# A change to a kernel

A Trainium2 kernel in raw Bass. Each change is traced through the code before it is run; then its result is given, and at the end why.

## The inputs

From the reference program:

~~~python
D_MODEL = 2048
BATCH = 1
SEQ = 256
DEPTH = 4
N_MIXERS = 3
ROPE_THETA = 10000.0
EPS = 1e-6
NEG = -1e30
DA_QK_DIM = 128
DA_V_DIM = 2 * DA_QK_DIM
DA_HEADS = D_MODEL // DA_V_DIM
DA_WIDTH = DA_HEADS * DA_V_DIM
DA_QBLOCK = 128
DA_IN = 2 * DA_HEADS * DA_QK_DIM * 2 + DA_WIDTH + DA_WIDTH
SW_HEAD_DIM = 64
SW_Q_HEADS = D_MODEL // SW_HEAD_DIM
SW_KV_HEADS = SW_Q_HEADS // 8
SW_GROUP = SW_Q_HEADS // SW_KV_HEADS
SW_WIDTH = SW_Q_HEADS * SW_HEAD_DIM
WINDOW = 128
SW_IN = SW_WIDTH + 2 * SW_KV_HEADS * SW_HEAD_DIM + SW_WIDTH
ML_HEADS = 8
ML_V_DIM = D_MODEL // ML_HEADS
ML_QK_DIM = ML_V_DIM // 2
ML_WIDTH = ML_HEADS * ML_V_DIM
ML_CHUNK = 64
ML_IN = 2 * ML_HEADS * ML_QK_DIM + ML_WIDTH + ML_WIDTH + 2 * ML_HEADS + ML_WIDTH
N_A = (DEPTH + 2) // 3
N_B = (DEPTH + 1) // 3
N_C = DEPTH // 3
kernel_name = "hybrid_diffattn_swa_sink_mlstm_gated"
_drawn_inputs = setup_inputs
def setup_inputs(seed: int = 0) -> dict:
    key = jax.random.key(seed)
    ks = jax.random.split(key, 16)
    f32 = jnp.float32
    nrm = lambda k, shape, s: jax.random.normal(k, shape, f32) * s
    x = jax.random.normal(ks[0], (BATCH, SEQ, D_MODEL), f32)
    positions = jnp.broadcast_to(jnp.arange(SEQ, dtype=jnp.int32), (BATCH, SEQ))
    norm_g = 1.0 + nrm(ks[1], (DEPTH, D_MODEL), 0.02)
    final_g = 1.0 + nrm(ks[2], (D_MODEL,), 0.02)
    da_w_in = nrm(ks[3], (N_A, D_MODEL, DA_IN), D_MODEL ** -0.5)
    da_w_out = nrm(ks[4], (N_A, DA_WIDTH, D_MODEL), DA_WIDTH ** -0.5)
    da_lambda = nrm(ks[5], (N_A, 4, DA_QK_DIM), 0.1)
    da_subln_g = 1.0 + nrm(ks[6], (N_A, DA_V_DIM), 0.02)
    sw_w_in = nrm(ks[7], (N_B, D_MODEL, SW_IN), D_MODEL ** -0.5)
    sw_w_out = nrm(ks[8], (N_B, SW_WIDTH, D_MODEL), SW_WIDTH ** -0.5)
    sw_sinks = nrm(ks[9], (N_B, SW_Q_HEADS), 0.5)
    ml_w_in = nrm(ks[10], (N_C, D_MODEL, ML_IN), D_MODEL ** -0.5)
    ib = nrm(ks[11], (N_C, ML_HEADS), 0.1)
    fb = 3.0 + nrm(ks[12], (N_C, ML_HEADS), 0.5)
    ml_b_gates = jnp.concatenate([ib, fb], axis=-1)
    ml_w_out = nrm(ks[13], (N_C, ML_WIDTH, D_MODEL), ML_WIDTH ** -0.5)
    ml_norm_g = 1.0 + nrm(ks[14], (N_C, ML_V_DIM), 0.02)
    return {"x": x, "positions": positions, "norm_g": norm_g, "final_g": final_g,
            "da_w_in": da_w_in, "da_w_out": da_w_out, "da_lambda": da_lambda, "da_subln_g": da_subln_g,
            "sw_w_in": sw_w_in, "sw_w_out": sw_w_out, "sw_sinks": sw_sinks,
            "ml_w_in": ml_w_in, "ml_b_gates": ml_b_gates, "ml_w_out": ml_w_out, "ml_norm_g": ml_norm_g}
def setup_inputs(seed=0):
    import zlib
    import numpy as np
    out = dict(_drawn_inputs(seed))
    spreads = {}
    factors = {'final_g': 2.766, 'da_subln_g': 4.482, 'sw_sinks': 5.723, 'ml_norm_g': 8.0}
    for name, (base, spread) in spreads.items():
        noise = np.random.default_rng([zlib.crc32(name.encode()), seed]).standard_normal(out[name].shape)
        drawn = base * np.exp(spread * noise) if base else spread * noise
        out[name] = __import__('jax').numpy.asarray(drawn.astype(out[name].dtype))
    for name, factor in factors.items():
        out[name] = (out[name] * factor).astype(out[name].dtype)
    return out
~~~

## The kernel

This version passes the check below. Parts that the changes do not touch are left out, as marked.

~~~python
import math
from contextlib import ExitStack
import numpy as np
import concourse.bass as bass
from concourse import mybir
P = 128
F32 = mybir.dt.float32
F32R = mybir.dt.float32r
I32 = mybir.dt.int32
ALU = mybir.AluOpType
ACT = mybir.ActivationFunctionType
AX_X = mybir.AxisListType.X
D = 2048
S = 256
T = S // P
KC = D // P
JW = 512
PAIRS = KC // 2
RING = 8
# ... lines 20 to 25 left out
LAYERS = [("da", 0), ("sw", 0), ("ml", 0), ("da", 1)]
NL = len(LAYERS)
HEAD_JOBS = {"da": 0, "sw": 1, "ml": 0}
ITER_JOBS = {"da": 4, "sw": 2, "ml": 4}
ITER_EMPTIED_BY = {"da": ["act", "act", "dve", "dve"], "sw": ["act", "dve"], "ml": ["act", "dve", "act", "dve"]}
OUT_JOBS = D // JW
# ... lines 32 to 38 stand in the diff
SW = dict(kv_evac=3, sink_set=10, v_stage=14, k_T=5, k_hi=9, k_lo=(10, 13), q_evac=11, q_T=11, q_hi=(15, 16), q_lo=(15, 15, 17, 18),
          score=12, softmax=16, p_T=14, p_copy=18, pv=(17, 19, 21, 23), o_sum=(22, 24, 26, 28),
          sink=(20, 24), den=(22, 25), g_tanh=19, gate=20, g_scale=(23, 26), g_T=(22, 24),
          o_gate=(26, 28), o_hi=(27, 29), o_lo=(29, 30))
ML = dict(qk_evac=11, qk_T=15, qk_copy=19, score=(17, 18), decay=(18, 19), weigh=(21, 22),
# ... lines 44 to 51 stand in the diff
    "x_sq":      ((0, 0, 8), (0, 0, 8), (0, 0, 8), (0, 0, 8)),
    "roped":     ((0, 0, 0), (0, 4, 0), (2, 2, 0), (0, 0, 0)),
    "k_hi":      ((0, 0, 0), (0, 0, 0), (4, 0, 0), (0, 0, 0)),
    "sink_set":  ((0, 0, 0), (0, 0, 0), (0, 1, 0), (0, 0, 0)),
    "v_staged":  ((0, 0, 0), (0, 0, 0), (0, 1, 0), (0, 0, 0)),
    "split_hi":  ((0, 0, 0), (0, 0, 0), (0, 4, 0), (0, 0, 0)),
    "split_lo":  ((0, 0, 0), (0, 0, 0), (0, 2, 0), (0, 0, 0)),
    "neg_max":   ((0, 0, 0), (0, 4, 0), (0, 8, 0), (0, 0, 0)),
    "qk_hi":     ((0, 0, 0), (0, 4, 0), (0, 0, 0), (0, 2, 0)),
    "v_hi":      ((0, 0, 0), (0, 2, 0), (0, 1, 0), (0, 2, 0)),
# ... lines 62 to 67 stand in the diff
    "ot_lo":     ((0, 0, 0), (0, 2, 0), (0, 0, 0), (0, 2, 0)),
    "ot_done":   ((0, 0, 0), (0, 0, 0), (0, 2, 0), (0, 0, 0)),
    "p_whole":   ((0, 0, 0), (0, 0, 0), (0, 0, 0), (0, 2, 0)),
# ... lines 71 to 81 left out
KINDS = ("start", "da", "sw", "ml")
def _bases():
    kinds = ["start"] + [k for k, _ in LAYERS]
    out = {}
    for name, by_kind in COUNTS.items():
        at, n = {}, 0
        for l, kind in enumerate(kinds):
            at[l - 1] = n
            head, per, tail = by_kind[KINDS.index(kind)]
# ... lines 91 to 98 left out
def in_iter(l, name, i, n):
    head, per, _ = _counts(l, name)
    return i * per + (BASE[name][l] + head + n)
def in_out(l, name, n):
    head, per, _ = _counts(l, name)
    return BASE[name][l] + head + per * ITERS + n
def _jobs():
    first, loop, out, by = [], [], [], []
    for kind, _ in LAYERS:
# ... lines 108 to 114 left out
JOB0, LOOP0, OUT0, EMPTIED_BY = _jobs()
# ... lines 116 to 132 left out
        self.at, self.per = self.n, per
# ... lines 134 to 142 left out
class Place:
    def __init__(self, l, phase, i, idx):
        self.l, self.kind, self.phase, self.i, self.idx = l, LAYERS[l][0], phase, i, idx
        self.period = PAIRS * ITER_JOBS[self.kind]
        self.first = isinstance(i, int)
        self.start = l == 0 and phase == "iter" and self.first
    def due(self, when):
        if self.phase == "iter" and when == self.idx:
            return self.i
        if self.phase == "iter" and when == self.idx + self.period and not self.first:
            return self.i - 1
        if self.phase == "out" and when == self.idx + self.period:
            return ITERS - 1
# ... lines 156 to 164 stand in the diff
    for p in range(PAIRS * HEAD_JOBS[kind]):
        pair(Place(l, "head", None, p), JOB0[l], 0, 0, p)
    for j in range(nj):
        for p in range(PAIRS):
            pair(Place(l, "iter", 0, j * PAIRS + p), LOOP0[l] + j, 0, j, p)
    with eng.Fori(1, ITERS) as i:
        if own:
            own.enter(i, OWN_STEPS[who, kind])
        for j in range(nj):
            for p in range(PAIRS):
                pair(Place(l, "iter", i, j * PAIRS + p), LOOP0[l] + j, i, j, p)
# ... lines 176 to 180 left out
def build(nc, x, positions, norm_g, final_g, da_w_in, da_w_out, da_lambda, da_subln_g, sw_w_in, sw_w_out,
          sw_sinks, ml_w_in, ml_b_gates, ml_w_out, ml_norm_g, freqs, out):
    ctx = ExitStack()
    with ctx:
# ... lines 185 to 188 left out
        xres = sb("xres", [P, T, D])
        xt_hi, xt_lo = sb("xt_hi", [P, KC, S], F32R), sb("xt_lo", [P, KC, S], F32R)
# ... lines 191 to 195 left out
        qs, gs = (sb(n, [P, T, JW]) for n in ("qs", "gs"))
# ... lines 197 to 203 left out
        th = sb("th", [P, T, JW])
        scr = sb("scr", [P, 8, BLK])
        scr_flat = scr[:].rearrange("p a b -> p (a b)")
# ... lines 207 to 217 left out
        gcol = sb("gcol", [P, NL * KC + 6])
# ... lines 219 to 265 left out
        th_rows = th[:].rearrange("p t (c n) -> p (t c) n", c=2)
        def q_part(hi, b, a):
            at = 64 * (a if hi else 1 - a)
            return q_split[at:at + 64].rearrange("p (b c a) n -> p b a c n", b=2, a=2)[:, b, a]
# ... lines 270 to 273 left out
        vs_row, gs_row = scr_flat[0:8], gs[0:8].rearrange("p t n -> p (t n)")
        o_blocks = scr_flat[:, 4 * BLK:4 * BLK + T * JW].rearrange("p (t j n) -> p t j n", t=T, j=4)
        o_dram = nc.dram_tensor("o_turning", (P, T * JW), F32, kind="Internal").ap()
# ... lines 277 to 282 stand in the diff
        gate_rows = th[0:32, 0, 0:S]
        def bank(name):
            return ctx.enter_context(nc.psum_tensor(name, [P, 512], F32))
# ... lines 286 to 290 left out
        raw_full = [sem(f"raw_full{s}") for s in range(PAIRS)]
        raw_half = [sem(f"raw_half{s}") for s in range(PAIRS)]
# ... lines 293 to 296 left out
        full = {n: sem(n + "_full") for n in ("tp_0", "tp_1", "sc_0", "sc_1")}
        free = {n: sem(n + "_free") for n in ("tp_0", "tp_1", "sc_0", "sc_1")}
        sig = {n: sem(n) for n in COUNTS if n not in full}
# ... lines 300 to 305 left out
        x_in = [None] + [sem(f"x_in{n}") for n in range(1, OUT_JOBS)]
# ... lines 307 to 311 left out
        def wait_emptied(eng, l, j, i=0):
            who, value = emptied(l, j, i)
            eng.wait_ge(act_emptied if who == "act" else dve_emptied, value)
        def scale_col(l, c2):
# ... lines 316 to 321 stand in the diff
                cols = slice(JW * n, JW * n + JW)
                sp.dma_start(xres[:, :, cols], x[0, :, cols].rearrange("(t p) n -> p t n", p=P)).then_inc(x_in[n], 16)
            def load_first(w):
                for p in range(PAIRS):
# ... lines 326 to 331 left out
                    if p == 0:
                        sp.dma_start(raw[:, 0, :], rows_of[:, 0]).then_inc(first_in, 16)
                        load_x0(1)
                        sp.dma_start(raw[:, 1, :], rows_of[:, 1]).then_inc(raw_full[0], 16)
                        continue
                    sp.dma_start(raw[:, 2 * s:2 * s + 2, :], rows_of).then_inc(raw_full[s], 16)
            def load_x0(c):
                cols = slice(S * c, S * c + S)
                sp.dma_start(xres[:, :, cols], x[0, :, cols].rearrange("(t p) n -> p t n", p=P)).then_inc(x0_in[c], 16)
            load_x0(0)
            def load_small():
                def small(dst, src):
                    sp.dma_start(dst, src).then_inc(small_in, 16)
# ... lines 345 to 351 left out
            def move_o(l, i, idx):
                at = idx + PAIRS * ITER_JOBS[LAYERS[l][0]]
                if LAYERS[l][0] == "sw":
                    return
                if at == DA["o_write"]:
                    sp.wait_ge(sig["o_turned"], in_iter(l, "o_turned", i, 1))
                    for b in range(4):
                        sp.dma_start(o_rows[:, :, :, b, :], o_blocks[32 * b:32 * b + 32]).then_inc(sig["o_written"], 16)
# ... lines 360 to 365 stand in the diff
                    s = q % PAIRS
                    sp.wait_ge(pairs_done, PAIRS * (OUT0[l] - 1) + q + 1)
# ... lines 368 to 373 stand in the diff
            def load(w, col, J, pair_of=0, also=None):
                for p in range(PAIRS):
                    s = p
                    sp.wait_ge(pairs_done, PAIRS * J + p + 1 - PAIRS)
                    rows_of = w[P * 2 * p:P * 2 * p + 2 * P, :].rearrange("(k p) n -> p k n", p=P)
                    if pair_of:
                        half = JW // 2
                        for a, arrived in enumerate((raw_half, raw_full)):
                            sp.dma_start(raw[:, 2 * s:2 * s + 2, half * a:half * a + half],
                                         rows_of[:, :, bass.ds(col + pair_of * a, half)]).then_inc(arrived[s], 16)
                    else:
                        sp.dma_start(raw[:, 2 * s:2 * s + 2, :], rows_of[:, :, bass.ds(col, JW)])\
                          .then_inc(raw_full[s], 16)
                    if also:
                        also(p)
            for l, (kind, n) in enumerate(LAYERS):
                w_in = {"da": da_w_in, "sw": sw_w_in, "ml": ml_w_in}[kind][n]
                w_out = {"da": da_w_out, "sw": sw_w_out, "ml": ml_w_out}[kind][n]
# ... lines 392 to 414 stand in the diff
                load_out(w_out, l)
            for t in range(T):
                rows_t = slice(P * t, P * t + P)
                sp.wait_ge(y_ready, 3 * t + 1)
                sp.dma_start(out[0, rows_t, 0:JW], xres[:, t, 0:JW]).then_inc(stored, 16)
                sp.wait_ge(y_act, 2 * t + 1)
                sp.dma_start(out[0, rows_t, JW:2 * JW], xres[:, t, JW:2 * JW]).then_inc(stored, 16)
                sp.wait_ge(y_ready, 3 * t + 3)
                sp.dma_start(out[0, rows_t, 3 * JW:], qs[:, t, :]).then_inc(stored, 16)
            sp.wait_ge(stored, 16 * 4 * T)
        @block.gpsimd
        def _(pool):
# ... lines 427 to 454 left out
            for l in range(NL):
                pool.wait_ge(x_summed, l + 1)
                inverse_root(rstd[:], x_ms[:], x_sum[:], D).then_inc(rstd_ready, 1)
# ... lines 458 to 477 left out
            for t in range(T):
                pool.wait_ge(x_summed, NL + t + 1)
                pool.tensor_tensor(rstd[:, t:t + 1], x_ms[:, t:t + 1], half_pow[:, 0:1], ALU.pow).then_inc(rstd_ready, 1)
        @block.scalar
        def _(act):
# ... lines 483 to 487 left out
            def start_up(idx):
# ... lines 489 to 502 left out
                if idx == 30:
                    act.wait_ge(wg_in, 16)
                    act.activation(wg_hi, wg_raw[:], ACT.Copy).then_inc(tables, 1)
            def turned_hi(dst, b, name, index, cols):
                act.wait_ge(full[name], index + 1)
                for c2 in range(2):
                    src = tp[b][:, S * c2:S * c2 + S]
                    col = cols[c2]
                    act.activation(dst(2 * b + c2), src, ACT.Copy, scale=1.0 if col is None else col)\
                       .then_inc(sig["t_hi"], 1)
            def x_square(l, n, t):
                if l >= 0 or n or t:
                    act.wait_ge(sig["x_sq"], in_out(l, "x_sq", 2 * n + t))
# ... lines 516 to 518 left out
                act.activation(junk_x[:], xres[:, t, JW * n:JW * n + JW], ACT.Square,
                               accum_out=x_ss[:, t, n:n + 1]).then_inc(sig["x_sq"], 1)
            def x_squares(l, n):
                for t in range(T):
                    x_square(l, n, t)
# ... lines 524 to 535 stand in the diff
            act.wait_ge(free["sc_1"], 1)
            x_half_turned_hi(-1, 0, 0)
            def evac(l, J, i, b, dst, heads=None):
                act.wait_ge(pairs_done, PAIRS * (J + 1))
                act.wait_ge(rstd_ready, 2 * l + 2)
                for t in range(T):
# ... lines 542 to 544 left out
                    act.activation(dst[:, t], src, ACT.Copy, scale=rstd[:, t:t + 1]).then_inc(act_emptied, 1)
            def v_evac(l, J, i, b, dst, heads=None):
                act.wait_ge(pairs_done, PAIRS * (J + 1))
                act.wait_ge(rstd_ready, 2 * l + 2)
                for t in range(T):
# ... lines 550 to 552 left out
                    act.activation(dst[:, t], src, ACT.Copy, scale=rstd[:, t:t + 1]).then_inc(sig["v_hi"], 1)
            def tanh_half(l, J, i, b, dst):
                act.wait_ge(pairs_done, PAIRS * (J + 1))
# ... lines 556 to 560 left out
            def take(dst, name, b_ap, index):
                act.wait_ge(full[name], index + 1)
                act.activation(dst, b_ap, ACT.Copy).then_inc(free[name], 1)
            def exps(l, i, m, slot):
                scale = (128 if LAYERS[l][0] == "da" else 64) ** -0.5
                act.wait_ge(sig["neg_max"], in_iter(l, "neg_max", i, m + 1))
                for t in range(T):
                    cols = slice(0, P) if t == 0 else slice(P, BLK)
                    act.activation(scr[:, slot, cols], scr[:, slot, cols], ACT.Exp, bias=neg_max_t[:, slot, t:t + 1],
                                   scale=scale, accum_out=exp_sum[:, slot, t:t + 1]).then_inc(sig["exp_done"], 1)
            def squares(l, i, h, scale=None):
                ml = LAYERS[l][0] == "ml"
                act.wait_ge(full[f"sc_{h}"], in_iter(l, f"sc_{h}", i, 2 if ml else 3))
                if ml:
                    act.wait_ge(full[f"tp_{h}"], in_iter(l, f"tp_{h}", i, 2))
                for t in range(T):
# ... lines 577 to 579 left out
                    act.activation(junk_o[:], ml_values(h, t)[:, 0:S] if ml else sc[h][:, S * t:S * t + S], ACT.Square,
                                   scale=1.0 if scale is None else scale(h, t),
                                   accum_out=o_ss[:, h, t:t + 1]).then_inc(sig["ssq_done"], 1)
            def o_turned_hi(l, i):
                act.wait_ge(sig["o_moved"], in_iter(l, "o_moved", i, 16))
                for c in range(4):
                    dst = ot_hi[:, bass.ds(4 * i + c, 1), :].rearrange("p a (j n) -> p (a j) n", n=32)
                    act.activation(dst, o_chunk(c), ACT.Copy, scale=scale_col(l, c % 2)).then_inc(sig["t_hi"], 1)
            def side_da(w, l):
# ... lines 589 to 593 left out
                if (i := w.due(DA["q_copy"])) is not None:
                    for b in range(2):
                        act.wait_ge(full[f"tp_{b}"], in_iter(l, f"tp_{b}", i, 1))
                        act.activation(q1_hi[:, 2 * b:2 * b + 2, :], turned(b)[:, :, P:S], ACT.Copy).then_inc(sig["qk_hi"], 1)
                if (i := w.due(DA["k_evac"])) is not None:
                    evac(l, job(i, 1), i, 1 - par, ks)
                if (i := w.due(DA["k_copy"])) is not None:
                    for b in range(2):
                        act.wait_ge(full[f"tp_{b}"], in_iter(l, f"tp_{b}", i, 2))
                        act.activation(kT_hi[:, 2 * b:2 * b + 2, :], turned(b), ACT.Copy).then_inc(sig["qk_hi"], 1)
# ... lines 604 to 608 left out
                for h in range(2):
                    if (i := w.due(DA["p_copy"][h])) is not None:
                        act.wait_ge(full[f"tp_{h}"], in_iter(l, f"tp_{h}", i, 3))
                        act.activation(p_hi[:, h, :], tp[h][:, 0:BLK], ACT.Copy).then_inc(sig["p_hi"], 1)
# ... lines 613 to 619 left out
            def side_sw(w, l):
# ... lines 621 to 639 left out
                for h in range(8):
                    if (i := w.due(SW["softmax"] + h)) is not None:
                        exps(l, i, h, h)
                    if (i := w.due(SW["p_copy"] + h)) is not None:
# ... lines 644 to 647 left out
                        act.activation(sw_p_hi[g % 2][:, b, :], tp[b][:, 0:BLK], ACT.Copy).then_inc(sig["p_hi"], 1)
# ... lines 649 to 657 left out
            def side_sw_first(w, l):
# ... lines 659 to 665 left out
                for b in range(2):
                    if (i := w.due(SW["o_hi"][b])) is not None:
                        act.wait_ge(free[f"tp_{b}"], in_iter(l, f"tp_{b}", i, 6))
                        act.activation(ot_hi[:, bass.ds(4 * i + 2 * b, 2), :], th_rows[:, 2 * b:2 * b + 2, :], ACT.Copy)\
                           .then_inc(sig["t_hi"], 1)
            to_view = scr_flat[:, 4 * BLK:4 * BLK + T * JW].rearrange("p (t n) -> p t n", t=T)
            def side_ml(w, l):
# ... lines 673 to 675 left out
                if w.phase == "iter" and w.first:
# ... lines 677 to 688 left out
                    if w.idx == 17:
                        act.wait_ge(full["tp_1"], in_head(l, "tp_1", 3))
                        act.activation(exp_nm[:], tp[1][:, 0:16].rearrange("p (t h) -> p t h", t=T), ACT.Exp, scale=-1.0)\
                           .then_inc(free["tp_1"], 1)
# ... lines 693 to 698 left out
                if (i := w.due(ML["qk_copy"])) is not None:
                    act.wait_ge(full["tp_0"], in_iter(l, "tp_0", i, 1))
                    act.activation(ml_q_hi[:, 0:2, :], turned(0), ACT.Copy).then_inc(sig["qk_hi"], 1)
                    act.wait_ge(full["tp_1"], in_iter(l, "tp_1", i, 1))
                    act.activation(ml_k0_hi[:, 0:2, :], turned(1)[:, :, 0:P], ACT.Copy).then_inc(sig["qk_hi"], 1)
                for h in range(2):
                    if (i := w.due(ML["decay"][h])) is not None:
                        act.wait_ge(sig["decay_arg"], in_iter(l, "decay_arg", i, h + 1))
                        act.activation(scr[:, h, :], scr[:, h, :], ACT.Exp, scale=-1.0).then_inc(sig["exp_done"], 1)
                for h in range(2):
                    if (i := w.due(ML["weigh"][h])) is not None:
                        act.wait_ge(sig["p_whole"], in_iter(l, "p_whole", i, h + 1))
                        act.activation(p_hi[:, h, :], scr[:, 2 + h, :], ACT.Copy).then_inc(sig["p_hi"], 1)
# ... lines 712 to 717 left out
                if (i := w.due(ML["o_tanh"])) is not None:
                    act.wait_ge(pairs_done, PAIRS * (job(i, 2) + 1))
                    for t in range(T):
                        act.activation(to_view[:, t, :], acc[par][t][:], ACT.Tanh, scale=rstd_half[:, t:t + 1])\
                           .then_inc(act_emptied, 1)
                if (i := w.due(ML["g_tanh"])) is not None:
                    tanh_half(l, job(i, 3), i, 1 - par, th)
                if (i := w.due(ML["o_split"])) is not None:
                    o_turned_hi(l, i)
            sides = {"da": side_da, "sw": side_sw, "ml": side_ml}
            def pair(w, j0, i, j, p):
                J = j0 + ITER_JOBS[w.kind] * i
# ... lines 730 to 736 stand in the diff
                else:
                    sides[w.kind](w, w.l)
                if w.start and w.idx == 0:
                    act.wait_ge(first_in, 16)
                    act.activation(w_hi[:, 0, :], raw[:, 0, :], ACT.Copy).then_inc(first_hi, 1)
                act.wait_ge(raw_full[p], 16 * J + 16)
                if w.kind == "ml" and w.phase == "iter" and j == 0:
                    act.wait_ge(raw_half[p], i * 16 + 16)
                if not (j0 == 0 and w.first and p < LAG):
                    act.wait_ge(pairs_done, PAIRS * J + p + 1 - LAG)
                q = 2 * (p % LAG)
                if w.start and w.idx == 0:
                    act.activation(w_hi[:, 1, :], raw[:, 1, :], ACT.Copy).then_inc(hi_ready, 1)
                else:
                    act.activation(w_hi[:, q:q + 2, :], raw[:, 2 * p:2 * p + 2, :], ACT.Copy).then_inc(hi_ready, 1)
# ... lines 752 to 757 left out
            act.wait_ge(y_gained, T * (OUT_JOBS - 1))
            for t in range(T):
                act.wait_ge(rstd_ready, 2 * NL + t + 1)
                for n in (1, 2):
                    part = xres[:, t, JW * n:JW * n + JW]
                    act.activation(part, part, ACT.Copy, scale=rstd[:, t:t + 1]).then_inc(y_act, 1)
                act.wait_ge(y_act, 2 * t + 2)
                act.dma_start(out[0, P * t:P * t + P, 2 * JW:3 * JW], xres[:, t, 2 * JW:3 * JW]).then_inc(stored, 16)
        @block.tensor
        def _(pe):
            def fill_wait(name, index):
                if not isinstance(index, int) or index > 0:
                    pe.wait_ge(free[name], index)
            def turn(dst, src, last=None):
                n = src.shape[0]
                m = pe.transpose(dst, src, ident[0:n, 0:n])
                if last is not None:
                    m.then_inc(full[last], 1)
            def turn_four(src, index, b):
                fill_wait(f"tp_{b}", index)
# ... lines 778 to 780 left out
                             src(t)[:, P * (2 * b + c):P * (2 * b + c) + P],
                             f"tp_{b}" if c + t == 2 else None)
            def turn_eight(src, index):
# ... lines 784 to 791 stand in the diff
            pe.wait_ge(gains_in, 16)
            turn(sc[1][:, 0:64], rows[0:64, :], "sc_1")
            for b in range(2):
                pe.wait_ge(x0_in[b], 16)
                turn_four(lambda t: xres[:, t, 0:JW], 0, b)
# ... lines 797 to 802 left out
            def weighted(out0, out1, h, va, vb):
                p = [(p_hi[:, h, P * c:P * c + P], p_lo[:, h, P * c:P * c + P]) for c in range(3)]
                first = three(out0, *p[0], *va, True, True)
                three(out1, *p[1], *va, True, False)
                return first, three(out1, *p[2], *vb, False, True)
            def mixed(h, index):
                name = f"sc_{h}"
                fill_wait(name, index)
# ... lines 811 to 839 left out
            def side_sw(w, l):
# ... lines 841 to 850 left out
                for g in range(4):
                    if (i := w.due(SW["pv"][g])) is not None:
# ... lines 853 to 857 left out
                        hi, lo = sw_p_hi[g % 2], sw_p_lo[g % 2]
# ... lines 859 to 893 left out
            def gates(w, l):
                if w.idx == 2:
# ... lines 896 to 900 left out
                    m.then_inc(full["tp_0"], 1)
                if w.idx == 4:
                    pe.wait_ge(free["tp_0"], in_head(l, "tp_0", 1))
                    for t in range(T):
                        m = pe.matmul(tp[1][:, 16 * t:16 * t + 16], gate_rows[:, P * t:P * t + P], fold[:], start=True, stop=True)
                    m.then_inc(full["tp_1"], 1)
                if w.idx == 7:
# ... lines 908 to 910 left out
                    pe.matmul(tp[1][:, 16:24], ones[:], lf[:, 0, :], start=True, stop=True).then_inc(full["tp_1"], 1)
# ... lines 912 to 929 left out
            def side_ml(w, l):
# ... lines 931 to 935 left out
                for h in range(2):
# ... lines 937 to 943 left out
                    if (i := w.due(ML["pv"][h])) is not None:
# ... lines 945 to 951 left out
                        first, last = weighted(ml_values(h, 0), ml_values(h, 1), h, va, vb)
                        first.then_inc(full[f"sc_{h}"], 1)
                        last.then_inc(full[f"tp_{h}"], 1)
            sides = {"da": side_da, "sw": side_sw, "ml": side_ml}
            def inputs_ready(w, j, p):
                if w.start and j == 0:
                    pe.wait_ge(free[f"tp_{p % 2}"], in_out(-1, f"tp_{p % 2}", p // 2 + 1))
                    return
                for b in {0: (0, 1), 6: (0,), 7: (1,)}.get(p, ()):
                    name = f"tp_{b}"
                    if w.phase == "out" and j == 0 and w.kind == "sw":
                        pe.wait_ge(sig["ot_done"], in_iter(w.l, "ot_done", ITERS - 2 if p == 0 else ITERS - 1,
                                                           2 if p == 0 else b + 1))
# ... lines 965 to 972 stand in the diff
                if w.start and w.idx == 0:
                    pe.wait_ge(first_lo, 1)
                else:
                    pe.wait_ge(lo_ready, PAIRS * J + p + 1)
                slot, whole = 2 * (p % LAG), 2 * p
                if w.phase == "out":
                    j, p = OUT_ORDER[w.idx]
                    j0 = OUT0[w.l] + j
                b = j0 % 2
                if p == 0:
                    if w.phase == "iter" and not w.first and j < 2:
# ... lines 984 to 991 left out
                hi, lo = (ot_hi, ot_lo) if w.phase == "out" else (xt_hi, xt_lo)
                def chunk(k, t):
                    c = slice(P * t, P * t + P)
                    at, at_lo = (slot + k - 2 * p) % RING, whole + k - 2 * p
                    stop = k == KC - 1 or (j0 == J0_LAST and t == 1 and k == KC - RING - 1)
                    return three(acc[b][t][:], hi[:, k, c], lo[:, k, c], w_hi[:, at, :], w_lo[:, at_lo, :], k == 0, stop)
                if J0_LAST == j0 and p >= PAIRS - LAG:
                    for k in (2 * p, 2 * p + 1):
                        m = chunk(k, 0)
                    if p == PAIRS - 1:
                        m.then_inc(tiles_done, 1)
                        wait_emptied(pe, NL - 1, J0_LAST - 1)
                        for n in range(2):
                            cols = slice(S * n, S * n + S)
                            for k in range(KC - RING, KC):
                                at, at_lo = (slot + k - 2 * p) % RING, whole + k - 2 * p
# ... lines 1008 to 1017 left out
                if w.start and w.idx in (0, 1, 3):
                    n = {0: 1, 1: 2, 3: 3}[w.idx]
                    pe.wait_ge(x_in[n], 16)
                    x_turn(-1, n)
                if w.start and w.idx == 5:
                    pe.wait_ge(gains_in, 48)
                    fill_wait("sc_1", 1)
# ... lines 1025 to 1033 stand in the diff
        @block.vector
        def _(dve):
            own = Own(dve, dve_own)
            def chain(instruction):
                own.step(instruction)
                own.wait()
            TWO_PI = 2 * math.pi
            c1 = float(np.float32(6.28125))
            c2 = math.floor((TWO_PI - c1) * 2 ** 20) / 2 ** 20
            c3 = float(np.float32(TWO_PI - c1 - c2))
# ... lines 1044 to 1066 left out
            dve.tensor_copy(gcol[:, 0:64], sc[1][:, 0:64]).then_inc(free["sc_1"], 1)
            dve.wait_ge(free["sc_1"], 1)
            def start_up(idx):
# ... lines 1070 to 1092 left out
                if idx == 15:
                    dve.wait_ge(full["sc_1"], 2)
                    dve.tensor_copy(gcol[:, 64:70], sc[1][:, 0:6]).then_inc(free["sc_1"], 1)
                    dve.wait_ge(free["sc_1"], 2)
                    for j, init in enumerate(inits):
                        cols = gcol[:, NL * KC + 2 * j:NL * KC + 2 * j + 2]
# ... lines 1099 to 1108 left out
            def turned_lo(dst_lo, dst_hi, b, name, index, cols, hi_at):
                dve.wait_ge(full[name], index + 1)
                dve.wait_ge(sig["t_hi"], hi_at + 2)
                for c2 in range(2):
                    src = tp[b][:, S * c2:S * c2 + S]
                    col = cols[c2]
                    op = dve.scalar_tensor_tensor(dst_lo(2 * b + c2), src, 1.0 if col is None else col,
                                                  dst_hi(2 * b + c2), ALU.mult, ALU.subtract)
                    if c2 == 1:
                        op.then_inc(free[name], 1)
# ... lines 1119 to 1130 stand in the diff
                    dve.wait_ge(free[f"sc_{h}"], in_iter(l, f"sc_{h}", i, uses))
                    if LAYERS[l][0] == "ml":
                        dve.wait_ge(free[f"tp_{h}"], in_iter(l, f"tp_{h}", i, 2))
                if not (isinstance(i, int) and i == 0):
                    dve.wait_ge(sig["o_moved"], in_iter(l, "o_moved", i, 0))
                op = dve.transpose(o_blocks.rearrange("p t j (k n) -> p t k j n", n=32),
                                   gs[:].rearrange("p t (k j n) -> p t k j n", k=4, j=4))
                op.then_inc(sig["o_turned"], 1)
            def o_turned_lo(l, i):
                dve.wait_ge(sig["o_moved"], in_iter(l, "o_moved", i, 16))
                for c in range(4):
                    lo, hi = (buf[:, bass.ds(4 * i + c, 1), :].rearrange("p a (j n) -> p (a j) n", n=32)
                              for buf in (ot_lo, ot_hi[:].bitcast(F32)))
                    if c % 2 == 0:
                        dve.wait_ge(sig["t_hi"], in_iter(l, "t_hi", i, c + 2))
# ... lines 1146 to 1148 left out
            def sum_squares(l):
                dve.wait_ge(sig["x_sq"], in_out(l, "x_sq", 8))
                dve.tensor_reduce(x_sum[:], x_ss[:], AX_X, ALU.add).then_inc(x_summed, 1)
            x_half_turned_lo(-1, 0, 0)
            def take(dst, name, b_ap, index):
                dve.wait_ge(full[name], index + 1)
                dve.tensor_copy(dst, b_ap).then_inc(free[name], 1)
# ... lines 1156 to 1169 left out
            def row_maxima(l, i, m, slot, bank, index, mask):
                kind = LAYERS[l][0]
                name = f"sc_{bank}"
                dve.wait_ge(full[name], index + 1)
# ... lines 1174 to 1189 left out
                dve.wait_ge(free[name], index + 1)
# ... lines 1191 to 1196 left out
            def gate(l, J, i, b, base_ap=None):
                dve.wait_ge(pairs_done, PAIRS * (J + 1))
# ... lines 1199 to 1390 left out
            def gates(w, l):
# ... lines 1392 to 1397 left out
                    dve.tensor_copy(gate_rows, tp[0][0:32, 0:S]).then_inc(free["tp_0"], 1)
# ... lines 1399 to 1420 left out
                    dve.tensor_copy(F_t[:].rearrange("p a b -> p (a b)"), tp[1][:, 0:24]).then_inc(free["tp_1"], 1)
# ... lines 1422 to 1429 left out
                    dve.tensor_copy(F_r[:], r[:, 1]).then_inc(free["tp_0"], 1)
                    dve.wait_ge(free["tp_0"], in_head(l, "tp_0", 2))
                    own.wait()
                for n in range(7):
                    if w.idx == 14 + n // 4:
                        step = 2 ** n
                        src, dst = (run_a, run_b) if n % 2 == 0 else (run_b, run_a)
# ... lines 1437 to 1442 left out
                if w.idx == 15:
                    src, dst = run_b, run_a
# ... lines 1445 to 1448 left out
                    hi, lo = (m_split[at:at + 8].rearrange("p (t n) -> p t n", t=T) for at in (0, 32))
                    dve.tensor_tensor(m_r[:], top, F_r[:], ALU.add).then_inc(gate_dve, 1)
                    chain(dve.tensor_copy(hi, top))
                    dve.tensor_tensor(lo, top, hi.bitcast(F32), ALU.subtract).then_inc(gate_dve, 1)
            to_view = scr_flat[:, 4 * BLK:4 * BLK + T * JW].rearrange("p (t n) -> p t n", t=T)
            def side_ml(w, l):
# ... lines 1455 to 1465 left out
                for h in range(2):
                    if (i := w.due(ML["decay"][h])) is not None:
# ... lines 1468 to 1473 left out
                        head = 2 * i + h
# ... lines 1475 to 1521 left out
            sides = {"da": side_da, "sw": side_sw, "ml": side_ml}
            def final_gain(n):
                dve.wait_ge(final_in, 16)
                dve.wait_ge(sig["x_sq"], in_out(NL - 1, "x_sq", 2 * n + 2))
                for t in range(T):
                    part = xres[:, t, JW * n:JW * n + JW]
                    dve.tensor_tensor(part, part, shared[:, JW * n:JW * n + JW], ALU.mult).then_inc(y_gained, 1)
            def add_residual(l, n):
                b = (OUT0[l] + n) % 2
                dve.wait_ge(pairs_done, PAIRS * OUT0[l] + X_END[n])
# ... lines 1532 to 1547 stand in the diff
                    dve.tensor_tensor(w_lo[:, 0, :], raw[:, 0, :], w_hi[:, 0, :].bitcast(F32), ALU.subtract)\
                       .then_inc(first_lo, 1)
                dve.wait_ge(hi_ready, PAIRS * J + p + 1)
                q = 2 * (p % LAG)
                if w.start and w.idx == 0:
                    dve.tensor_tensor(w_lo[:, 1, :], raw[:, 1, :], w_hi[:, 1, :].bitcast(F32), ALU.subtract)\
                       .then_inc(lo_ready, 1)
                else:
                    two = slice(2 * p, 2 * p + 2)
                    dve.tensor_tensor(w_lo[:, two, :], raw[:, two, :], w_hi[:, q:q + 2, :].bitcast(F32),
                                      ALU.subtract).then_inc(lo_ready, 1)
# ... lines 1559 to 1564 left out
            dve.wait_ge(sig["x_sq"], in_out(NL - 1, "x_sq", 2 * last))
            dve.wait_ge(pairs_done, PAIRS * J0_LAST + PAIRS - LAG)
            part = xres[:, 1, JW * last:]
            chain(dve.tensor_tensor(part, part, acc[J0_LAST % 2][1][:], ALU.add))
            def add_and_square(t, n):
                cols = slice(JW * last + S * n, JW * last + S * n + S)
# ... lines 1571 to 1583 left out
            for t in range(T):
# ... lines 1585 to 1587 left out
                dve.wait_ge(rstd_ready, 2 * NL + t + 1)
                scale = rstd[:, t:t + 1]
                part = xres[:, t, 0:JW]
                dve.tensor_scalar(part, part, scale, None, ALU.mult).then_inc(y_ready, 1)
# ... lines 1592 to 1594 left out
                dve.tensor_scalar(qs[:, t, 0:S], qs[:, t, 0:S], scale, None, ALU.mult).then_inc(y_ready, 1)
# ... lines 1596 to 1614 left out
~~~

## The check

Each version is built for the chip and then run in the instruction-level simulator with its race detector on. The run must end, and the outputs must be finite and agree with the reference within bounds. A version can fail by a data race, a semaphore race, a deadlock, NaN or inf, wrong values, a read of memory that it has not written, or a refusal by the build. The simulator fills memory that was never written with NaN and refuses most reads of bytes that still belong to an earlier tile. The race detector takes semaphore waits and drains, with what follows from them, as order. Queue order serves between TensorE's matmuls and transposes, except in the row-tile case below; on another engine it does not order a compute instruction's write after an earlier compute instruction's read, whatever the distance. It also counts as data races, when nothing orders them, two engines on one PSUM bank and 32-partition quadrant, reads included; two matmuls from different row tiles of one tiling mode into one bank and quadrant; and two Pool instructions in which different Q7 cores both read or both write the same 16 partitions, the cores being counted from each operand's start partition. A wait on an engine's compute instruction covers its earlier compute instructions. Most reads of SBUF or PSUM bytes last written under another tensor's name are refused, padding included.

## Change 1, to the kernel above

~~~diff
--- before.py
+++ after.py
@@ -32,7 +32,11 @@
 BLK = 3 * P
 OUT_ORDER = ([(0, p) for p in range(6)] + [(1, p) for p in range(6)] + [(0, 6), (0, 7), (1, 6), (1, 7)]
              + [(n, p) for n in (2, 3) for p in range(PAIRS)])
-X_SUM, X_TURN, X_SPLIT, X_END = (18, 20, 27, 3), (16, 18, 25, 1), (20, 22, 29, 5), (14, 16, 24, 32)
+X_SUM, X_TURN, X_TOTAL, X_END = (18, 20, 27, 35), 33, 37, (14, 16, 24, 32)
+X_WRITE, X_READ = (22, 24, 31, 39), (24, 26, 33, 41)
+X_SPLIT, X_SPLIT_PE = (24, 26, 33, 40), 37
+X_GAIN = (20, 22, 29)
+MOVED = {"da": 4, "sw": 3, "ml": 4}
 DA = dict(q_evac=11, q_T=10, q_copy=14, k_evac=19, k_T=18, k_copy=22, v_evac=27,
           score=20, softmax=24, diff=(26, 28), p_T=(24, 26), p_copy=(28, 30), pv=(27, 29), ssq=(31, 33),
           g_tanh=35, gate=36, mix=37, o_write=42, o_read=44, o_split=43)
@@ -44,8 +48,8 @@
           v_evac=19, pv=(20, 21), den=25, ssq=26, comb=29, o_tanh=27,
           g_tanh=35, gate=36, mix=37, o_write=42, o_read=44, o_split=43)
 COUNTS = {
-    "tp_0":      ((0, 0, 4), (0, 3, 4), (0, 6, 4), (2, 2, 4)),
-    "tp_1":      ((0, 0, 4), (0, 3, 4), (0, 6, 4), (3, 2, 4)),
+    "tp_0":      ((0, 0, 4), (0, 3, 0), (0, 6, 1), (2, 2, 0)),
+    "tp_1":      ((0, 0, 4), (0, 3, 0), (0, 6, 1), (3, 2, 0)),
     "sc_0":      ((0, 0, 0), (0, 3, 0), (0, 8, 0), (2, 2, 0)),
     "sc_1":      ((2, 0, 0), (0, 3, 0), (1, 4, 0), (2, 2, 0)),
     "t_hi":      ((0, 0, 16), (0, 4, 16), (0, 2, 16), (0, 4, 16)),
@@ -62,6 +66,12 @@
     "p_hi":      ((0, 0, 0), (0, 2, 0), (0, 8, 0), (0, 2, 0)),
     "o_rest":    ((0, 0, 0), (0, 0, 0), (0, 4, 0), (0, 0, 0)),
     "g_scaled":  ((0, 0, 0), (0, 0, 0), (0, 2, 0), (0, 0, 0)),
+    "x_turned":  ((0, 0, 0), (0, 0, 4), (0, 0, 3), (0, 0, 4)),
+    "x_written_0": ((0, 0, 0), (0, 0, 128), (0, 0, 128), (0, 0, 128)),
+    "x_written_1": ((0, 0, 0), (0, 0, 128), (0, 0, 64), (0, 0, 128)),
+    "x_moved_0": ((0, 0, 0), (0, 0, 32), (0, 0, 32), (0, 0, 32)),
+    "x_moved_1": ((0, 0, 0), (0, 0, 32), (0, 0, 16), (0, 0, 32)),
+    "x_lo":      ((0, 0, 0), (0, 0, 4), (0, 0, 3), (0, 0, 4)),
     "o_turned":  ((0, 0, 0), (0, 1, 0), (0, 0, 0), (0, 1, 0)),
     "o_written": ((0, 0, 0), (0, 64, 0), (0, 0, 0), (0, 64, 0)),
     "o_moved":   ((0, 0, 0), (0, 16, 0), (0, 0, 0), (0, 16, 0)),
@@ -156,9 +166,13 @@
         return None
     def x_due(self, places):
         if self.phase == "out":
-            return (self.l, places.index(self.idx)) if self.idx in places[:-1] else None
-        opening = self.phase == "head" or (self.phase == "iter" and self.first and not HEAD_JOBS[self.kind])
-        return (self.l - 1, OUT_JOBS - 1) if opening and self.idx == places[-1] and self.l > 0 else None
+            return (self.l, places.index(self.idx)) if self.idx in places else None
+        if self.phase == "iter" and not self.first or self.l == 0:
+            return None
+        at = PAIRS * OUT_JOBS + self.idx + (PAIRS * HEAD_JOBS[self.kind] if self.phase == "iter" else 0)
+        return (self.l - 1, places.index(at)) if at in places else None
+def x_split_at(l):
+    return X_SPLIT if MOVED[LAYERS[l][0]] == OUT_JOBS else X_SPLIT[:3] + (X_SPLIT_PE,)
 def walk(eng, l, pair, own=None, who=None):
     kind = LAYERS[l][0]
     nj = ITER_JOBS[kind]
@@ -277,6 +291,18 @@
         o_rows = o_dram.rearrange("(j n) (t i r) -> n t j i r", j=4, t=T, i=4)
         def o_chunk(c):
             return th[:].rearrange("p t (j k n) -> p (t j) k n", j=4, k=4)[:, :, c, :]
+        x_dram = [nc.dram_tensor(f"x_turning{b}", (P, T * JW), F32, kind="Internal").ap() for b in range(2)]
+        x_rows = [d.rearrange("(j n) (t i r) -> n t j i r", j=4, t=T, i=4) for d in x_dram]
+        x_blocks = [scr_flat[:, 4 * BLK:4 * BLK + T * JW].rearrange("p (t j n) -> p t j n", t=T, j=4),
+                    gs[:].rearrange("p t (j n) -> p t j n", j=4)]
+        x_landed = [th, qs]
+        def x_chunk(n, c):
+            return x_landed[n % 2][:].rearrange("p t (j k n) -> p (t j) k n", j=4, k=4)[:, :, c, :]
+        def x_on_pe(l, n):
+            return l < 0 or l < NL - 1 and n >= MOVED[LAYERS[l][0]]
+        def x_tp(l, n):
+            use = n if l < 0 else n - MOVED[LAYERS[l][0]]
+            return [in_out(l, f"tp_{b}", use) for b in range(2)]
         RUN = T * (PAD + P)
         run_a, run_b = (vs_row[:, RUN * n:RUN * n + RUN].rearrange("p (t n) -> p t n", t=T) for n in range(2))
         F_r, m_r = (gs_row[:, S * n:S * n + S].rearrange("p (t n) -> p t n", t=T) for n in range(2))
@@ -316,6 +342,9 @@
             kind, j = LAYERS[l]
             at = NL * KC + {"da": 2 * j, "ml": 4}.get(kind, 0) + c2
             return None if kind == "sw" else gcol[:, at:at + 1]
+        def x_split_due(w):
+            l = w.l if w.phase == "out" else w.l - 1
+            return w.x_due(x_split_at(l)) if l >= 0 else None
         @block.sync
         def _(sp):
             def load_x(n):
@@ -360,6 +389,20 @@
                 if at == DA["o_read"]:
                     sp.wait_ge(sig["o_written"], in_iter(l, "o_written", i, 64))
                     sp.dma_start(th[:].rearrange("p t n -> p (t n)"), o_dram).then_inc(sig["o_moved"], 16)
+            def move_x(l, at):
+                for n in range(MOVED[LAYERS[l][0]] if 0 <= l < NL - 1 else 0):
+                    b, use = n % 2, n // 2
+                    if at == X_WRITE[n]:
+                        sp.wait_ge(sig["x_turned"], in_out(l, "x_turned", n + 1))
+                        for i in range(4):
+                            sp.dma_start(x_rows[b][:, :, :, i, :], x_blocks[b][32 * i:32 * i + 32])\
+                              .then_inc(sig[f"x_written_{b}"], 16)
+                    if at == X_READ[n]:
+                        sp.wait_ge(sig[f"x_written_{b}"], in_out(l, f"x_written_{b}", 64 * (use + 1)))
+                        if use:
+                            sp.wait_ge(sig["x_lo"], in_out(l, "x_lo", n - 1))
+                        sp.dma_start(x_landed[b][:].rearrange("p t n -> p (t n)"), x_dram[b])\
+                          .then_inc(sig[f"x_moved_{b}"], 16)
             def load_out(w, l):
                 for q in range(len(OUT_ORDER)):
                     n, p = OUT_ORDER[q]
@@ -368,6 +411,7 @@
                     rows_of = w[P * 2 * p:P * 2 * p + 2 * P, :].rearrange("(k p) n -> p k n", p=P)
                     sp.dma_start(raw[:, 2 * s:2 * s + 2, :], rows_of[:, :, JW * n:JW * n + JW]).then_inc(raw_full[s], 16)
                     move_o(l, ITERS - 1, q)
+                    move_x(l, q)
                     if l == NL - 1 and q == 2 * PAIRS:
                         sp.dma_start(shared[:],
                                      final_g.rearrange("(a n) -> a n", a=1).to_broadcast([P, D])).then_inc(final_in, 16)
@@ -392,23 +436,29 @@
                 def iteration(i):
                     J = LOOP0[l] + ITER_JOBS[kind] * i
                     opening = l == 0 and isinstance(i, int)
-                    moves = None if isinstance(i, int) else lambda p: move_o(l, i - 1, PAIRS + p)
+                    ahead = PAIRS * (OUT_JOBS + HEAD_JOBS[kind])
+                    def moves(p):
+                        if isinstance(i, int):
+                            move_x(l - 1, ahead + PAIRS + p)
+                        else:
+                            move_o(l, i - 1, PAIRS + p)
+                    moves_0 = (lambda p: move_x(l - 1, ahead + p)) if isinstance(i, int) else None
                     if kind == "da":
                         for j in range(4):
                             if opening and j == 0:
                                 load_first(w_in)
                             else:
-                                load(w_in, D * j + JW * i, J + j, also=moves if j == 1 else None)
+                                load(w_in, D * j + JW * i, J + j, also={0: moves_0, 1: moves}.get(j))
                     elif kind == "sw":
-                        load(w_in, JW * i, J)
+                        load(w_in, JW * i, J, also=moves_0)
                         load(w_in, D + JW + JW * i, J + 1)
                     else:
-                        load(w_in, JW // 2 * i, J, pair_of=D // 2)
+                        load(w_in, JW // 2 * i, J, pair_of=D // 2, also=moves_0)
                         load(w_in, D + JW * i, J + 1, also=moves)
                         load(w_in, 2 * D + JW * i, J + 2)
                         load(w_in, 3 * D + 16 + JW * i, J + 3)
                 if kind == "sw":
-                    load(w_in, D, JOB0[l])
+                    load(w_in, D, JOB0[l], also=lambda p: move_x(l - 1, PAIRS * OUT_JOBS + p))
                 iteration(0)
                 with sp.Fori(1, ITERS) as i:
                     iteration(i)
@@ -524,12 +574,19 @@
             def x_turned_hi(l, n):
                 if l == NL - 1:
                     return
+                if not x_on_pe(l, n):
+                    act.wait_ge(sig[f"x_moved_{n % 2}"], in_out(l, f"x_moved_{n % 2}", 16 * (n // 2 + 1)))
+                    for c in range(4):
+                        at = KC * (l + 1) + 4 * n + c
+                        dst = xt_hi[:, 4 * n + c, :].rearrange("p (j n) -> p j n", n=32)
+                        act.activation(dst, x_chunk(n, c), ACT.Copy, scale=gcol[:, at:at + 1]).then_inc(sig["t_hi"], 1)
+                    return
                 for b in range(2):
                     x_half_turned_hi(l, n, b)
             def x_half_turned_hi(l, n, b):
                 at = KC * (l + 1) + 4 * n + 2 * b
                 cols = [gcol[:, at + c2:at + c2 + 1] for c2 in range(2)]
-                turned_hi(lambda c: xt_hi[:, 4 * n + c, :], b, f"tp_{b}", in_out(l, f"tp_{b}", n), cols)
+                turned_hi(lambda c: xt_hi[:, 4 * n + c, :], b, f"tp_{b}", x_tp(l, n)[b], cols)
             act.dma_start(rows[0:64, :], norm_g.rearrange("l (c p) -> (l c) p", p=P)).then_inc(gains_in, 16)
             act.wait_ge(consts, 1)
             act.activation(junk_x[:, 0:1], ident[:, 0:1], ACT.Copy).then_inc(act_started, 1)
@@ -730,7 +787,7 @@
                 if (ln := w.x_due(X_SUM)) is not None:
                     wait_emptied(act, ln[0], OUT0[ln[0]] + ln[1])
                     x_squares(*ln)
-                if (ln := w.x_due(X_SPLIT)) is not None:
+                if (ln := x_split_due(w)) is not None:
                     x_turned_hi(*ln)
                 if w.kind == "sw":
                     side_sw_first(w, w.l)
@@ -784,8 +841,7 @@
                 for b in range(2):
                     turn_four(src, index[b], b)
             def x_turn(l, n):
-                if l < NL - 1:
-                    turn_eight(lambda t: xres[:, t, JW * n:JW * n + JW], [in_out(l, f"tp_{b}", n) for b in range(2)])
+                turn_eight(lambda t: xres[:, t, JW * n:JW * n + JW], x_tp(l, n))
             pe.wait_ge(consts, 1)
             for _ in range(5):
                 pe.matmul(sc[0][:, 0:P], ident[:], ident[:], start=True, stop=True)
@@ -965,8 +1021,11 @@
                     elif w.phase == "out" and j == 0:
                         pe.wait_ge(sig["ot_lo"], in_iter(w.l, "ot_lo", ITERS - 2 if p == 0 else ITERS - 1,
                                                          2 if p == 0 else b + 1))
-                    if w.first_job_of_layer:
-                        pe.wait_ge(free[name], in_out(w.l - 1, name, 3 if p == 0 else 4))
+                if w.first_job_of_layer:
+                    for b in {6: (0,), 7: (1,)}.get(p, ()) if x_on_pe(w.l - 1, OUT_JOBS - 1) else ():
+                        pe.wait_ge(free[f"tp_{b}"], x_tp(w.l - 1, OUT_JOBS - 1)[b] + 1)
+                    if p % 2 == 0 and not x_on_pe(w.l - 1, p // 2):
+                        pe.wait_ge(sig["x_lo"], in_out(w.l - 1, "x_lo", p // 2 + 1))
             def pair(w, j0, i, j, p):
                 J = j0 + ITER_JOBS[w.kind] * i
                 w.first_job_of_layer = j0 == JOB0[w.l] and (w.phase == "head" or w.first)
@@ -1025,9 +1084,9 @@
                     pe.transpose(sc[1][:, 0:6], rows[64:70, :], ident[64:70, 64:70]).then_inc(full["sc_1"], 1)
                 if w.start and w.idx == 28:
                     pe.wait_ge(consts, 6)
-                if (ln := w.x_due(X_TURN)) is not None:
-                    wait_emptied(pe, ln[0], OUT0[ln[0]] + ln[1])
-                    x_turn(*ln)
+                if (ln := w.x_due((X_TURN,))) is not None and x_on_pe(ln[0], OUT_JOBS - 1):
+                    wait_emptied(pe, ln[0], OUT0[ln[0]] + OUT_JOBS - 1)
+                    x_turn(ln[0], OUT_JOBS - 1)
                 sides[w.kind](w, w.l)
             for l in range(NL):
                 walk(pe, l, pair)
@@ -1119,12 +1178,23 @@
             def x_turned_lo(l, n):
                 if l == NL - 1:
                     return
+                if not x_on_pe(l, n):
+                    dve.wait_ge(sig[f"x_moved_{n % 2}"], in_out(l, f"x_moved_{n % 2}", 16 * (n // 2 + 1)))
+                    for c in range(4):
+                        at = KC * (l + 1) + 4 * n + c
+                        lo, hi = (buf[:, 4 * n + c, :].rearrange("p (j n) -> p j n", n=32)
+                                  for buf in (xt_lo, xt_hi[:].bitcast(F32)))
+                        if c % 2 == 0:
+                            dve.wait_ge(sig["t_hi"], in_out(l, "t_hi", 4 * n + c + 2))
+                        op = dve.scalar_tensor_tensor(lo, x_chunk(n, c), gcol[:, at:at + 1], hi, ALU.mult, ALU.subtract)
+                    op.then_inc(sig["x_lo"], 1)
+                    return
                 for b in range(2):
                     x_half_turned_lo(l, n, b)
             def x_half_turned_lo(l, n, b):
                 at = KC * (l + 1) + 4 * n + 2 * b
                 turned_lo(lambda c: xt_lo[:, 4 * n + c, :], lambda c: xt_hi[:, 4 * n + c, :].bitcast(F32), b, f"tp_{b}",
-                          in_out(l, f"tp_{b}", n), [gcol[:, at + c2:at + c2 + 1] for c2 in range(2)],
+                          x_tp(l, n)[b], [gcol[:, at + c2:at + c2 + 1] for c2 in range(2)],
                           in_out(l, "t_hi", 4 * n + 2 * b))
             def o_turn(l, i, uses):
                 for h in range(2):
@@ -1532,16 +1602,21 @@
                 for t in range(T):
                     part = xres[:, t, JW * n:JW * n + JW]
                     dve.tensor_tensor(part, part, acc[b][t][:], ALU.add).then_inc(dve_emptied, 1)
+                if l < NL - 1 and not x_on_pe(l, n):
+                    wait_emptied(dve, l, OUT0[l] + n)
+                    dve.transpose(x_blocks[n % 2].rearrange("p t j (k n) -> p t k j n", n=32),
+                                  xres[:, :, JW * n:JW * n + JW].rearrange("p t (k j n) -> p t k j n", k=4, j=4))\
+                       .then_inc(sig["x_turned"], 1)
             def pair(w, j0, i, j, p):
                 J = j0 + ITER_JOBS[w.kind] * i
                 if (ln := w.x_due(X_SUM)) is not None:
                     add_residual(*ln)
-                if (ln := w.x_due(X_SPLIT)) is not None:
+                if (ln := w.x_due((X_TOTAL,))) is not None:
+                    sum_squares(ln[0])
+                if (ln := x_split_due(w)) is not None:
                     x_turned_lo(*ln)
-                    if ln[1] == OUT_JOBS - 1:
-                        sum_squares(ln[0])
-                    if ln[0] == NL - 1:
-                        final_gain(ln[1])
+                if (ln := w.x_due(X_GAIN)) is not None and ln[0] == NL - 1:
+                    final_gain(ln[1])
                 sides[w.kind](w, w.l)
                 if w.start and w.idx == 0:
                     dve.wait_ge(first_hi, 1)
~~~

### Trace

**Step 1. The hunks in order.**
- Constants: last sum at 35, `X_TURN` 33, `X_TOTAL` 37, `X_WRITE`, `X_READ`, new `X_SPLIT`, `X_GAIN`, `MOVED`.
- `COUNTS`: tp tails become 0 (da, ml) and 1 (sw); six new semaphores.
- `x_due`: places continue into the next layer as 32 + idx, plus 8 after a head job.
- Setup: DRAM `x_turning0/1`; `x_blocks` = scr columns 1536..2559 and `gs`; `x_landed` = `th`, `qs`; `x_on_pe`, `x_tp`.
- SP: `move_x`, called from `load_out`, the sw head and iteration 0.
- ACT and DVE: a moved split for each n, with `x_lo` on DVE.
- PE: `x_turn` only for n = 3 of sw; new waits in `inputs_ready`.
- DVE: a transpose after the residual; total and gain get their own places.

**Step 2. Are the counts consistent?** For da, n = 0..3 give `x_turned` 4, `x_lo` 4, each `x_written_b` 2·4·16 = 128 and each `x_moved_b` 32. For sw, n = 0,1,2 give 3, 3, `x_written_0` 128, `x_written_1` 64, moved 32 and 16. The table matches. `t_hi` gets four per n, 16 in all. The sw tp tail is 1, with `use = n - 3` = 0. The start row keeps 4 and `x_tp(-1, n)` uses n.

**Step 3. Does SP visit every place?** `load_out` covers q = 0..31. For da and ml, iteration 0 passes 32+p in its first job and 40+p in its second. For sw, the head passes 32+p and iteration 0 passes 40+p. Places 33, 39 and 41 are therefore each hit once. In the ml load the `pair_of` branch still reaches `also(p)`. In the loop `moves_0` is None and `moves` is `move_o` as before. At l = 0, `move_x(-1, ..)` has an empty range.

**Step 4. Is the data layout right?** The DVE transpose puts x[32i+n', t, 128k+32j+r] at block row 32i+r, columns (t, j, k, n'). The DMA for i stores it at DRAM row 32j+r, columns (t, i, k, n'). `x_chunk(n, c)` takes k = c, so partition 32j+r holds feature 128c+32j+r, and the (t i), n' order is token order. This is what `xt_hi[:, 4n+c, :]` needs, with gain column KC(l+1)+4n+c. The four DMAs fill all 128 rows by 1024 columns, so no byte read later is unwritten. The source differs from `o_turn` only in a token stride of D; it is fp32 in SBUF, in whole 32-blocks.

**Step 5. Can the split at 24 hang?** ACT and DVE wait there for `x_moved_0` 16. SP at q = 22 needs `x_turned` 1, given by DVE at 18, and pair 14 finished; its q = 24 load needs pair 16. ACT has prepared pairs to 23, so both arrive. n = 1 (20, 24, 26) and n = 2 (27, 31, 33) have the same shape.

**Step 6. Can n = 3 hang?** DVE sums at 35, SP writes at 39 and reads at 41, and the split stands at 40, before SP's own index. The load at 41 needs `pairs_done` through pair 33. PE pair 32 waits for `x_lo` 1, pair 34 for 2, pair 36 for 3 and pair 38 for 4. Pair 33 needs `x_lo` 1, the bank that DVE emptied at 27, and weights prepared long before 40. ACT's pair 39 needs pair 35 done, hence `x_lo` 2, from DVE at 26. No cycle: SP reads, DVE gives `x_lo` 4, and PE passes pair 38.

**Step 7. The sw to ml edge.** After pair 33, PE waits until DVE has emptied n = 3 at place 35. DVE needs weights through 34, and ACT's 34 needs pair 30. Then the turn is split at 37. Pairs 38 and 39 wait for `free["tp_b"]` ≥ `x_tp` + 1. The gate matmul at ml idx 2 has its waits left out. It stood before the final split at idx 5 already, and the tp base moves with `COUNTS`. A tp wait there on the n = 3 release would cover DVE's earlier `x_lo` work and, through `t_hi`, ACT's.

**Step 8. Are landing buffers reused safely?** The `th` read at 33 waits for `x_lo` 1, the `qs` read at 41 for `x_lo` 2. DVE's c = 2 step waits for `t_hi` of 4n+4, so all four ACT reads precede `x_lo`. The first DMA into `th` follows `x_turned` 1 at DVE 18; the old DVE split of o at 11 had waited for ACT's hi copies. Next-layer `qs` evacuation waits for the last pair of iteration 0's first job, which follows PE's last `x_lo` wait (4, or 3 after sw). For ml, `gate_rows` lies in `th`; its copy follows PE's gate matmul.

**Step 9. Are staging buffers and DRAM ordered?** The scr block is rewritten at 27, after DVE waited for `x_moved_0` at 24, which follows `x_written_0` 64. `gs` is rewritten at 35, after the wait at 26. The same chain through `x_turned` 3 and 4 puts each second DRAM write after the first read. The second group of 64 increments starts after the first was waited for, so no partial count can mix. Old `gs` and scr contents in da and ml are consumed before `o_moved`, which DVE waited for at idx 11. In sw, g_T of the last iteration is at out index 8 and the last `o_lo` at 14, before 18; its buffer reads lie partly in omitted lines.

**Step 10. xres and the new transpose.** DVE pipelining would make the fresh sum unsafe to read; the Trainium skill's Vector page says its DRAIN does not cover a same-engine read after write. `wait_emptied(dve, l, OUT0[l] + n)` closes that. ACT only reads `xres` then.

**Step 11. xt overwrite.** ACT at 24 writes `xt_hi`; the chain from `x_moved` through `x_turned` to pair 13 of the out phase puts it after the last projection matmul.

**Step 12. Sums and final layer.** `X_TOTAL` 37 is DVE's next-layer idx 5, after ACT's squares at 35; `rstd` is first used later. For layer 3, the split functions return, `X_GAIN` keeps 20, 22, 29, and no turn, move or total is due. `x_due` returns None in loop iterations.

**Step 13. Weighing.** No printed line gives a fault. What remains is whether omitted aliases, such as `junk_x`, overlap the newly used spans at 27 to 41. The riskiest access is the DMA into `qs` at 41 and its split at 40, closed by `sp.wait_ge(sig["x_lo"], in_out(l, "x_lo", n - 1))` and by pair 38's wait for `x_lo` 4. The forecast is a pass.

Verdict before the run: it passes the check (chance of passing: 80 in 100).

### Result

The version passed the check. It also gave the right result on a Trainium2 chip.

## Why change 1 passed

A near version deadlocked:

~~~text
DeadlockException: Deadlock detected!
simulate(): machine quiescent with 7 timeline(s) still parked — deadlock:
  The program has branches, so an instruction said to be still to come may never run.
  Core 0: DVE is stuck at I-13583 (EventSemaphore, just before kernel.py:1642): y_gained (Sem190) is 4 and must be >= 6. Everything found on this core that adds to it has run; DVE I-13565 (TensorTensor, kernel.py:1597) is the last in program order.
  Core 0: ACT is stuck at I-4308 (EventSemaphore, just before kernel.py:819): y_gained (Sem190) is 4 and must be >= 6. Everything found on this core that adds to it has run; DVE I-13565 (TensorTensor, kernel.py:1597) is the last in program order.
[cut]
~~~

From that version to this one:

~~~diff
--- before.py
+++ after.py
@@ -36,4 +36,5 @@
 X_WRITE, X_READ = (22, 24, 31, 39), (24, 26, 33, 41)
 X_SPLIT, X_SPLIT_PE = (24, 26, 33, 40), 37
+X_GAIN = (20, 22, 29)
 MOVED = {"da": 4, "sw": 3, "ml": 4}
 DA = dict(q_evac=11, q_T=10, q_copy=14, k_evac=19, k_T=18, k_copy=22, v_evac=27,
@@ -1615,6 +1616,6 @@
                 if (ln := x_split_due(w)) is not None:
                     x_turned_lo(*ln)
-                    if ln[0] == NL - 1:
-                        final_gain(ln[1])
+                if (ln := w.x_due(X_GAIN)) is not None and ln[0] == NL - 1:
+                    final_gain(ln[1])
                 sides[w.kind](w, w.l)
                 if w.start and w.idx == 0:
~~~

The place that could most easily have broken is the last layer. `X_SPLIT = (24, 26, 33, 40)` now runs past an out phase, whose 32 places are 0 to 31. For layers 0 to 2, `x_due` carries the places past 31 into the next layer: 33 and 40 for da and ml, and 33 and `X_SPLIT_PE` = 37 for sw. Layer 3 has no next layer, so nothing hung on those two places ever runs there.

The near version called `final_gain(ln[1])` under the split's `if`. For layer 3 that fired at 24 and 26 only. Each call gives T = 2 increments, so `y_gained` stopped at 4. ACT's `act.wait_ge(y_gained, T * (OUT_JOBS - 1))` asks for 2·3 = 6. The message says exactly this: "y_gained (Sem190) is 4 and must be >= 6", on both ACT and DVE.

The passing version gives the gain its own tuple, `X_GAIN = (20, 22, 29)`. All three places are at most 31, so three calls give 6. Each call comes after its residual sum on DVE (18, 20, 27). `dve.wait_ge(sig["x_sq"], in_out(NL - 1, "x_sq", 2 * n + 2))` orders it after ACT's squares of that column block. The deciding rule comes from the code (`x_due`, the place count) and from the message.

The trace in hindsight. The forecast was right. Step 12 comes nearest to the deciding point: it notes that `X_GAIN` keeps 20, 22, 29, and that no turn, move or total is due for layer 3. It does not test those places against the limit of 31 or count `y_gained` to 6, so the risk shown by the near version is touched but not closed.

Steps 7 and 9 rest partly on left-out lines (the gate matmul's waits, the late sw buffer reads), and step 13 leaves possible aliases such as `junk_x` open. The simulator pass found no race or unwritten read there; the right result on the chip agrees, but does not prove each ordering.

To carry over. When a change moves scheduled places past the end of a phase so that they continue in the next layer, check for the last layer every action hung on those places, and recount the semaphore total that its waiters ask for.
